# A change to a kernel

A Trainium2 kernel in Tile for eight cores. Each change is traced through the code before it is run; then its result is given, and at the end why.

## The inputs

From the reference program:

~~~python
D_MODEL = 1024
BATCH = 1
SEQ = 256
DEPTH = 1
D_MIX = D_MODEL
D_CONV = D_MIX // 2
D_ATTN = D_MIX - D_CONV
CONV_WIDTH = 3
ATTN_HEADS = 8
HEAD_DIM = D_ATTN // ATTN_HEADS
MOBA_BLOCK = 256
MOBA_TOPK = 3
Q_CHUNK = 128
D_PROJ = 3 * D_CONV + 3 * D_ATTN
PEER_HEADS = 8
PEER_NKEYS = 128
PEER_N = PEER_NKEYS * PEER_NKEYS
PEER_DKEY = 256
PEER_TOPK = 16
PEER_CHUNK = 128
EPS = 1e-6
NEG = -1e30
kernel_name = "hymba_conv_moba_peer_block"
_drawn_inputs = setup_float32
def setup_float32(seed: int = 0) -> dict:
    key = jax.random.key(0)
    ks = jax.random.split(key, 16)
    f32 = jnp.float32
    nrm = lambda k, shape, sc: jax.random.normal(k, shape, f32) * sc
    gain = lambda k, n: 1.0 + 0.02 * jax.random.normal(k, (DEPTH, n), f32)
    return {
        "x": jax.random.normal(ks[0], (BATCH, SEQ, D_MODEL), f32),
        "norm_mix_g": gain(ks[1], D_MODEL),
        "w_in": nrm(ks[2], (DEPTH, D_MODEL, D_PROJ), D_MODEL ** -0.5),
        "conv_w": nrm(ks[3], (DEPTH, CONV_WIDTH, D_CONV), CONV_WIDTH ** -0.5),
        "norm_conv_out_g": gain(ks[4], D_CONV),
        "norm_attn_out_g": gain(ks[5], D_ATTN),
        "w_out": nrm(ks[6], (DEPTH, D_MIX, D_MODEL), D_MIX ** -0.5),
        "norm_ffn_g": gain(ks[7], D_MODEL),
        "peer_w_query": nrm(ks[8], (DEPTH, D_MODEL, PEER_HEADS * PEER_DKEY), D_MODEL ** -0.5),
        "peer_sub_keys1": nrm(ks[9], (DEPTH, PEER_HEADS, PEER_NKEYS, PEER_DKEY // 2), (PEER_DKEY // 2) ** -0.5),
        "peer_sub_keys2": nrm(ks[10], (DEPTH, PEER_HEADS, PEER_NKEYS, PEER_DKEY // 2), (PEER_DKEY // 2) ** -0.5),
        "peer_down": nrm(ks[11], (DEPTH, PEER_N, D_MODEL), D_MODEL ** -0.5),
        "peer_up": nrm(ks[12], (DEPTH, PEER_N, D_MODEL), 0.5),
        "final_norm_g": 1.0 + 0.02 * jax.random.normal(ks[13], (D_MODEL,), f32),
    }
def setup_float32(seed=0):
    import zlib
    import numpy as np
    out = dict(_drawn_inputs(seed))
    spreads = {}
    factors = {}
    for name, (base, spread) in spreads.items():
        noise = np.random.default_rng([zlib.crc32(name.encode()), seed]).standard_normal(out[name].shape)
        drawn = base * np.exp(spread * noise) if base else spread * noise
        out[name] = __import__('jax').numpy.asarray(drawn.astype(out[name].dtype))
    for name, factor in factors.items():
        out[name] = (out[name] * factor).astype(out[name].dtype)
    return out
def setup_inputs():
    return {k: jnp.asarray(v).astype(jnp.bfloat16) for k, v in setup_float32(0).items()}
~~~

## The kernel

This version passes the check below.

~~~python
import numpy as np
from concourse import mybir, bass
G8 = [list(range(8))]
A = mybir.AluOpType
AF = mybir.ActivationFunctionType
BF = mybir.dt.bfloat16
F32 = mybir.dt.float32
U32 = mybir.dt.uint32
I32 = mybir.dt.int32
X = mybir.AxisListType.X
EPS = 1e-6
NEG = -1e30
def input_shard_spec():
    c = ("core_a", "core_b", "hbm")
    return {
        "conv_w": (None, None, c),
        "norm_ffn_g": (None, c),
        "norm_attn_out_g": (None, c),
        "norm_conv_out_g": (None, c),
        "w_out": (None, None, c),
        "peer_w_query": (None, None, c),
        "peer_sub_keys1": (None, c, None, None),
        "peer_sub_keys2": (None, c, None, None),
        "peer_down": (None, c, None),
        "peer_up": (None, c, None),
    }
def kernel(tc, ins, outs):
    nc = tc.nc
    V, S, P, T = nc.vector, nc.scalar, nc.gpsimd, nc.tensor
    out = outs[0]
    with tc.sbuf_pool(name="sb", bufs=1) as pool, tc.psum_pool(name="ps", bufs=2) as pp:
        def sb(name, shape, dt=BF, tag=None):
            return pool.tile(list(shape), dt, name=name, tag=tag or name)
        def psD(name="psd", dt=F32, n=512):
            return pp.tile([128, n], dt, name=name, tag="D")
        def psS(name="pss", dt=F32, n=512):
            return pp.tile([128, n], dt, name=name, tag="S")
        def psG(name="psg", dt=F32, n=512):
            return pp.tile([128, n], dt, name=name, tag="G")
        def psO(name="pso", dt=F32, n=512):
            return pp.tile([128, n], dt, name=name, tag="O")
        SY, DA = mybir.DependencyClass.Sync, mybir.DependencyReason.DATA
        def gate(later, first):
            tc.add_manual_dep(later.ins, first.ins.name, mybir.DependencyInfo(SY, DA), reason="pace the weight loads")
        xs = sb("xs", [128, 2, 1024], tag="t0")
        x = ins["x"][0]
        grow = sb("grow", [8, 128])
        for tt in range(2):
            (nc.sync, nc.scalar)[tt].dma_start(out=xs[:, tt, :], in_=x[tt * 128 : tt * 128 + 128, :])
        nc.scalar.dma_start(out=grow[:], in_=ins["norm_mix_g"][0].rearrange("(a b) -> a b", a=8))
        pid = nc.sync.partition_id()
        wi = ins["w_in"][0]
        w = sb("w", [128, 8, 6, 64], tag="t3")
        def load_w(s, base):
            nc.sync.dma_start(
                out=w[:, :, s, :],
                in_=wi[:, bass.ds(pid * 64 + base, 64)].rearrange("(a p) f -> p a f", p=128),
            )
        load_w(0, 1536)
        load_w(1, 2048)
        load_w(2, 512)
        load_w(3, 1024)
        load_w(5, 0)
        load_w(4, 2560)
        wo = sb("wo", [128, 8, 128], tag="gs1")
        wod = ins["w_out"][0]
        nc.sync.dma_start(out=wo[64:128], in_=wod[0:512, :].rearrange("(p a) f -> p a f", p=64))
        nc.sync.dma_start(out=wo[0:64], in_=wod[512:1024, :].rearrange("(p a) f -> p a f", p=64))
        keys = sb("keys", [128, 2, 128])
        nc.sync.dma_start(out=keys[:, 0, :], in_=ins["peer_sub_keys1"][0, 0])
        nc.sync.dma_start(out=keys[:, 1, :], in_=ins["peer_sub_keys2"][0, 0])
        by_dve = (8, 9, 10, 11, 12, 13, 14, 15)
        dn = [sb(f"dn{i}", [128, 1024]) for i in range(8)]
        dnx = sb("dnx", [128, 8, 4, 256])
        dt = {e: sb(f"dt{e}", [128, 4, 128], F32) for e in by_dve}
        dnd = ins["peer_down"][0].rearrange("(a p) f -> p a f", p=128)
        wq = sb("wq", [128, 8, 256], tag="t2")
        up = sb("up", [128, 16, 1024])
        upd = ins["peer_up"][0].rearrange("(a p) f -> p a f", p=128)
        def load_dn(i):
            return nc.sync.dma_start(out=dn[i][:], in_=dnd[:, i, :])
        def load_blocks(i0, i1):
            rows = ins["peer_down"][0][128 * i0 : 128 * i1, :].rearrange("(ea j) f -> j ea f", j=32)
            dst = dnx[:, i0 - 8 : i1 - 8].rearrange("p e a f -> p (e a) f")
            return [nc.sync.dma_start(out=dst[32 * c : 32 * c + 32], in_=rows[:, :, 256 * c : 256 * c + 256]) for c in range(4)]
        def load_up(i):
            return nc.sync.dma_start(out=up[:, 2 * i : 2 * i + 2, :], in_=upd[:, 2 * i : 2 * i + 2, :])
        for i in (0, 1, 2, 3, 4):
            load_dn(i)
        g1 = [load_dn(5), load_dn(6)] + [nc.sync.dma_start(out=wq[:], in_=ins["peer_w_query"][0].rearrange("(p n) f -> p n f", n=8))]
        g2 = load_blocks(8, 11) + [load_dn(7)] + load_blocks(11, 16) + [load_up(i) for i in (0, 1, 2, 3)]
        g3 = [load_up(i) for i in (4, 5)]
        gfin = sb("gfin", [128, 128])
        gfd = ins["final_norm_g"].rearrange("(b f) -> b f", b=8)
        for b in range(8):
            g3.append(nc.sync.dma_start(out=gfin[16 * b : 16 * b + 16], in_=gfd[b : b + 1].broadcast_to([16, 128])))
        dmat = sb("dmat", [128, 128], I32)
        P.iota(dmat[:], pattern=[[1, 128]], base=128, channel_multiplier=-1)
        blki = sb("blki", [16, 2, 128], I32)
        first = P.iota(blki[:], pattern=[[1, 2], [0, 128]], base=0, channel_multiplier=1)
        cw = sb("cw", [64, 3])
        gsm = sb("gsm", [128, 2])
        with tc.issue_after(first.ins):
            nc.gpsimd.dma_start(out=cw[:], in_=ins["conv_w"][0].rearrange("k c -> c k"))
            nc.gpsimd.dma_start(out=gsm[:, 0:1], in_=ins["norm_ffn_g"][0].unsqueeze(1))
            nc.gpsimd.dma_start(out=gsm[0:64, 1:2], in_=ins["norm_attn_out_g"][0].unsqueeze(1))
            nc.gpsimd.dma_start(out=gsm[64:128, 1:2], in_=ins["norm_conv_out_g"][0].unsqueeze(1))
        iow = sb("iow", [128, 4, 128], I32)
        P.iota(iow[:], pattern=[[0, 4], [1, 128]], base=0, channel_multiplier=0)
        iorep = sb("iorep", [128, 128, 8])
        P.iota(iorep[:], pattern=[[1, 128], [0, 8]], base=0, channel_multiplier=0, allow_small_or_imprecise_dtypes=True)
        every1 = sb("every1", [128, 8, 256])
        rows1 = sb("rows1", [16, 256])
        xg = sb("xg", [128, 8, 256])
        rows2 = sb("rows2", [8, 256])
        ev3 = sb("ev3", [128, 8, 96])
        ge = [[sb(f"ge{i}{h}", [128, 8, 128]) for h in range(2)] for i in range(2)]
        red = [[sb(f"red{i}{n}", [128, 8, 64]) for n in range(2)] for i in range(2)]
        parts = [(red[i][n], p0, p1) for i in range(2) for n in range(2) for p0, p1 in (((0, 96), (96, 128)) if i + n == 2 else ((0, 128),))]
        evf = [sb(f"evf{i}", [128, 1024]) for i in range(2)]
        xown = sb("xown", [128, 2, 128])
        bufs = [every1[0:64], every1[64:128], rows1, xg, rows2, xown, ev3, *ge[0], *ge[1]]
        bufs += [t[p0:p1] for t, p0, p1 in parts] + [evf[i][:, 512 * h : 512 * h + 512] for i in range(2) for h in range(2)]
        order = {mybir.EngineType.PE, mybir.EngineType.Activation, mybir.EngineType.DVE}
        with tc.collective(replica_groups=G8, shared_outs=[b[:] for b in bufs], sems=len(bufs)) as cc, tc.manual_schedule(engines=order):
            sems = list(cc.sems)
            def send(dst, src, **kw):
                s = sems.pop(0)
                inc = cc.remote_dma_broadcast_einops(dst, src, remote_sem=s, **kw)
                cc.wait_inc(s, inc, acquire=[dst])
            S.preload_act_table_set("natural_log_exp_and_others")
            wz = sb("wz", [128, 256])
            V.memset(wz[:], 0.0)
            def spin(n, ps=psO):
                wps = ps("wps")
                for i in range(n):
                    T.matmul(wps[:, 0:256], wz[:, 0:128], wz[:], start=True, stop=True)
            spin(11)
            onesf = sb("onesf", [128, 128], F32)
            V.memset(onesf[:], 1.0)
            eps = sb("eps", [128, 1], F32)
            V.memset(eps[:], EPS)
            onesb = sb("onesb", [128, 128])
            V.memset(onesb[:], 1.0)
            onec = sb("onec", [128, 1])
            V.memset(onec[:], 1.0)
            blk = sb("blk", [128, 2])
            V.memset(blk[:], 0.0)
            V.memset(blk[0:64, 0:1], 1.0)
            V.memset(blk[64:128, 1:2], 1.0)
            voff = sb("voff", [128, 2, 2], F32)
            V.memset(voff[:], 0.0)
            V.memset(voff[:, :, 0:1], 0.25)
            u = sb("u", [64, 256], F32)
            uh = sb("uh", [64, 258])
            ul = sb("ul", [64, 258])
            V.memset(uh[:, 0:2], 0.0)
            V.memset(ul[:, 0:2], 0.0)
            identf = sb("identf", [128, 128], F32)
            V.tensor_scalar(identf[:], dmat[:], 128.0, None, A.is_equal)
            ident = sb("ident", [128, 128])
            V.tensor_copy(ident[:], identf[:])
            cmask = sb("cmask", [128, 128])
            V.tensor_scalar(cmask[:], dmat[:], 128.0, NEG, A.is_gt, A.mult)
            d16 = sb("d16", [128, 128], I32)
            V.tensor_scalar(d16[:], dmat[:], 15, None, A.bitwise_and)
            m16 = sb("m16", [128, 128])
            V.tensor_scalar(m16[:], d16[:], 0.0, None, A.is_equal)
            ssq = sb("ssq", [128, 2], F32)
            xj = sb("xj", [128, 2, 1024], tag="av1")
            V.tensor_tensor_reduce(xj[:, 0, :], xs[:, 0, :], xs[:, 0, :], 1.0, 0.0, A.mult, A.add, ssq[:, 0:1])
            S.activation(xj[:, 1, :], xs[:, 1, :], AF.Square, accum_out=ssq[:, 1:2])
            lnc = sb("lnc", [128, 2], F32)
            rstd = sb("rstd", [128, 2], F32)
            rs8 = sb("rs8", [128, 2], F32)
            S.activation(lnc[:], ssq[:], AF.Ln, bias=eps[:], scale=1.0 / 1024)
            S.activation(rstd[:], lnc[:], AF.Exp, scale=-0.5)
            dg = sb("dg", [128, 2, 128], F32)
            xT = sb("xT", [128, 8, 256], tag="t1")
            gps = psS("gps", BF, 1024)
            gT = sb("gT", [128, 8], F32)
            pvs = [(psD, psG)[p % 2]("xtp", BF, 1024)[:, 0:512].rearrange("p (k t) -> p k t", k=2) for p in range(4)]
            for tt in range(2):
                if tt == 1:
                    T.transpose(gps[:, 0:8], grow[:], ident[0:8, 0:8])
                    V.tensor_copy(gT[:], gps[:, 0:8])
                for p in range(4):
                    for k in range(2):
                        T.transpose(pvs[p][:, k, tt * 128 : tt * 128 + 128], xs[:, tt, (2 * p + k) * 128 : (2 * p + k) * 128 + 128], ident[:])
            def evac(p):
                V.tensor_tensor(xT[:, 2 * p : 2 * p + 2, :], pvs[p], gT[:, 2 * p : 2 * p + 2].unsqueeze(2).broadcast_to([128, 2, 256]), A.mult)
            evac(0)
            for k in range(2):
                S.activation(xT[:, 2 + k, :], pvs[1][:, k, :], AF.Copy, scale=gT[:, 2 + k : 3 + k])
            evac(2)
            for tt in range(2):
                V.tensor_scalar(dg[:, tt, :], identf[:], rstd[:, tt : tt + 1], None, A.mult)
            evac(3)
            rps = psS("rps")
            qk = psO("qk")
            rx = sb("rx", [128, 256], F32)
            rx2 = sb("rx2", [128, 256], F32)
            for k in range(6):
                T.matmul(qk[:, 0:256], w[:, k, 0:2, :], xT[:, k, :], start=(k == 0), stop=False)
            T.matmul(rps[:, 0:256], onesf[:], dg[:].rearrange("p a t -> p (a t)"), start=True, stop=True)
            for k in range(6, 8):
                T.matmul(qk[:, 0:256], w[:, k, 0:2, :], xT[:, k, :], start=False, stop=(k == 7))
            S.activation(rx[:], rps[:, 0:256], AF.Copy)
            V.tensor_scalar(rs8[:], rstd[:], 0.125, None, A.mult)
            S.activation(rx2[:], rps[:, 0:256], AF.Square)
            chp = psD("chp")
            for k in range(8):
                T.matmul(chp[:, 0:256], w[:, k, 2:4, :], xT[:, k, :], start=(k == 0), stop=(k == 7))
            gf = sb("gf", [128, 2], F32)
            P.tensor_copy(gf[:], gsm[:])
            cwf = sb("cwf", [64, 3], F32)
            P.tensor_copy(cwf[:], cw[:])
            cdg = sb("cdg", [64, 3, 64])
            for k in range(3):
                P.tensor_scalar(cdg[:, k, :], identf[0:64, 0:64], cwf[:, k : k + 1], None, A.mult)
            pidg = nc.gpsimd.partition_id()
            xsl = sb("xsl", [128, 2, 128])
            P.tensor_copy(xsl[:], xs[:, :, bass.ds(pidg * 128, 128)])
            qT = sb("qT", [64, 256])
            kT = sb("kT", [64, 256])
            V.tensor_tensor(kT[:], qk[64:128, 0:256], rx[64:128, :], A.mult)
            V.tensor_copy(qT[:], qk[0:64, 0:256])
            hS = sb("hS", [64, 256], F32)
            V.tensor_tensor(hS[:], chp[64:128, 0:256], rx2[64:128, :], A.mult)
            mT = sb("mT", [128, 256])
            sq1 = sb("sq1", [128, 256])
            rmax = sb("rmax", [128, 2], F32)
            nb = sb("nb", [128, 2], F32)
            rsum = sb("rsum", [128, 2], F32)
            rinv = sb("rinv", [128, 2], F32)
            pr = sb("pr", [128, 2, 256])
            pn = sb("pn", [128, 2, 256])
            spt = [psG("sps0"), psO("sps1")]
            for qt in (1, 0):
                n = 128 * (qt + 1)
                sv = spt[qt][:, 0:n]
                T.matmul(sv, qT[:, qt * 128 : qt * 128 + 128], kT[:, 0:n], start=True, stop=False)
                T.matmul(spt[qt][:, n - 128 : n], ident[:], cmask[:], start=False, stop=True)
                V.reduce_max(rmax[:, qt : qt + 1], sv, axis=X)
                V.scalar_tensor_tensor(nb[:, qt : qt + 1], rmax[:, qt : qt + 1], -1.0, rs8[:, qt : qt + 1], A.mult, A.mult)
                S.activation(pr[:, qt, 0:n], sv, AF.Exp, bias=nb[:, qt : qt + 1], scale=rs8[:, qt : qt + 1], accum_out=rsum[:, qt : qt + 1])
            bps = psD("bps")
            for k in range(8):
                T.matmul(bps[0:64, 0:256], w[:, k, 5, :], xT[:, k, :], start=(k == 0), stop=(k == 7))
            vps = psS("vps")
            for tt in range(2):
                for k in range(8):
                    T.matmul(vps[:, tt * 64 : tt * 64 + 64], xT[:, k, tt * 128 : tt * 128 + 128], w[:, k, 4, :], start=(k == 0), stop=(k == 7))
            bR = sb("bR", [64, 256], F32)
            bS = sb("bS", [64, 256], F32)
            vv = sb("vv", [128, 2, 64])
            def norm_p(qt):
                n = 128 * (qt + 1)
                V.reciprocal(rinv[:, qt : qt + 1], rsum[:, qt : qt + 1])
                V.tensor_scalar(pn[:, qt, 0:n], pr[:, qt, 0:n], rinv[:, qt : qt + 1], None, A.mult)
            V.tensor_tensor(u[:], chp[0:64, 0:256], hS[:], A.mult)
            P.tensor_copy(uh[:, 2:258], u[:])
            norm_p(1)
            norm_p(0)
            V.tensor_tensor(ul[:, 2:258], u[:], uh[:, 2:258], A.subtract)
            S.activation(bR[:], bps[0:64, 0:256], AF.Copy)
            for tt in range(2):
                S.activation(vv[:, tt, :], vps[:, tt * 64 : tt * 64 + 64], AF.Copy, scale=rstd[:, tt : tt + 1])
            P.tensor_tensor(bS[:], bR[:], rx[0:64, :], A.mult)
            ptp = psO("ptp", BF, 1024)
            pT = sb("pT", [128, 384])
            yps = psS("yps")
            for k in range(3):
                T.matmul(yps[0:64, 0:256], cdg[:, k, :], uh[:, k : k + 256], start=(k == 0), stop=False)
            T.transpose(ptp[:, 128:256], pn[:, 1, 0:128], ident[:])
            T.transpose(ptp[:, 256:384], pn[:, 1, 128:256], ident[:])
            T.transpose(ptp[:, 0:128], pn[:, 0, 0:128], ident[:])
            V.tensor_copy(pT[:], ptp[:, 0:384])
            for k in range(3):
                T.matmul(yps[0:64, 0:256], cdg[:, k, :], ul[:, k : k + 256], start=False, stop=(k == 2))
            ops = psG("ops")
            T.matmul(ops[0:64, 0:256], vv[:, 0, :], pT[:, 0:256], start=True, stop=False)
            T.matmul(ops[0:64, 128:256], vv[:, 1, :], pT[:, 256:384], start=False, stop=True)
            y3 = sb("y3", [64, 256], F32)
            V.scalar_tensor_tensor(mT[64:128, :], yps[0:64, 0:256], gf[64:128, 1:2], bS[:], A.mult, A.mult)
            send(every1[64:128], mT[64:128, :], repeat="R (q b) f -> S (R q) b f", sizes={"q": 8})
            V.tensor_tensor(y3[:], yps[0:64, 0:256], bS[:], A.mult)
            S.activation(mT[0:64, :], ops[0:64, 0:256], AF.Copy, scale=gf[0:64, 1:2])
            send(every1[0:64], mT[0:64, :], repeat="R (q b) f -> S (R q) b f", sizes={"q": 8})
            S.activation(sq1[0:64, :], ops[0:64, 0:256], AF.Square)
            S.activation(sq1[64:128, :], y3[:], AF.Square)
            def tr_pe(e, ps=psO):
                tp = ps("tp", BF, 1024)
                for k in range(8):
                    T.transpose(tp[:, k * 128 : k * 128 + 128], dn[e][:].rearrange("p (m n) -> p n m", n=8)[:, k], ident[:])
                return e, tp
            def tr_cp(h, eng):
                e, tp = h
                if eng is S:
                    S.activation(dn[e][:], tp[:], AF.Copy)
                else:
                    V.tensor_copy(dn[e][:], tp[:])
            def tr(e, eng):
                tr_cp(tr_pe(e), eng)
            h0, h1 = tr_pe(0), tr_pe(1)
            r1p = psS("r1p")
            r1m = T.matmul(r1p[0:2, 0:256], blk[:], sq1[:], start=True, stop=True)
            r1 = sb("r1", [2, 256])
            V.tensor_copy(r1[:], r1p[0:2, 0:256])
            for d in g1:
                gate(d, r1m)
            send(rows1[:], r1[:], repeat="R p f -> S (R p) f")
            blkj = sb("blkj", [16, 2, 128], I32)
            V.tensor_scalar(blkj[:], blki[:], 1, None, A.bitwise_and)
            blk16 = sb("blk16", [16, 2, 128])
            V.tensor_scalar(blk16[:], blkj[:], 0.0, None, A.is_equal)
            ktp = psG("ktp", BF, 1024)
            kyT = sb("kyT", [128, 2, 128])
            for hf in range(2):
                T.transpose(ktp[:, hf * 128 : hf * 128 + 128], keys[:, hf, :], ident[:])
            V.tensor_copy(kyT[:].rearrange("p a b -> p (a b)"), ktp[:, 0:256])
            tr_cp(h0, V)
            tr_cp(h1, S)
            pC, pA = psG("pC"), psG("pA")
            def proj(p, ps, tt, r):
                sl = slice(tt * 128, tt * 128 + 128)
                T.matmul(p[:, sl], every1[ps, r, sl], wo[ps, r, :], start=(r == 0), stop=(r == 7))
            at, cv = slice(0, 64), slice(64, 128)
            for r in range(8):
                proj(pC, cv, 0, r)
            pidv = nc.vector.partition_id()
            selc = sb("selc", [128, 16])
            V.tensor_copy(selc[:], ident[:, bass.ds(pidv * 16, 16)])
            def rms_bcast(name, sp, shape, count, dt=F32):
                ln = sb(name + "l", shape, F32, tag="lnr")
                r = sb(name, shape, dt)
                S.activation(ln[:], sp, AF.Ln, bias=eps[:], scale=1.0 / count)
                S.activation(r[:], ln[:], AF.Exp, scale=-0.5)
                return r
            s1 = psS("s1")
            for tt in range(2):
                T.matmul(s1[:, 2 * tt : 2 * tt + 2], rows1[:, tt * 128 : tt * 128 + 128], blk16[:, :, 0], start=True, stop=True)
            r4 = rms_bcast("r4", s1[:, 0:4], [128, 4], 512)
            for r in range(8):
                proj(pC, cv, 1, r)
                proj(pA, at, 0, r)
            for r in range(8):
                proj(pA, at, 1, r)
            tC = sb("tC", [128, 2, 128], F32)
            x1 = sb("x1", [128, 2, 128], F32)
            for dst, p, q, add in ((tC, pC, 1, xsl), (x1, pA, 0, tC)):
                for tt in range(2):
                    V.scalar_tensor_tensor(dst[:, tt, :], p[:, tt * 128 : tt * 128 + 128], r4[:, 2 * tt + q : 2 * tt + q + 1], add[:, tt, :], A.mult, A.add)
            h2_ = tr_pe(2)
            x1g = sb("x1g", [128, 256])
            xtp = [psG("x1t0"), psO("x1t1")]
            for tt in range(2):
                T.transpose(xtp[tt][:, 0:128], x1[:, tt, :], identf[:])
            S.activation(x1g[:, 0:128], xtp[0][:, 0:128], AF.Copy, scale=gf[:, 0:1])
            V.tensor_scalar(x1g[:, 128:256], xtp[1][:, 0:128], gf[:, 0:1], None, A.mult)
            send(xg[:], x1g[:], repeat="R (q b) f -> S (R q) b f", sizes={"q": 16})
            sq2 = sb("sq2", [128, 2, 128])
            r2c = sb("r2c", [128, 2])
            with nc.allow_low_precision(reason="summed in fp32, rounded once"):
                for tt in range(2):
                    S.activation(sq2[:, tt, :], x1[:, tt, :], AF.Square, accum_out=r2c[:, tt : tt + 1])
            x1s = sb("x1s", [128, 2, 128])
            P.tensor_copy(x1s[:], x1[:])
            h3, h4 = tr_pe(3, psD), tr_pe(4, psD)
            tr_cp(h2_, V)
            r2p = psS("r2p")
            for tt in range(2):
                r2m = T.matmul(r2p[0:1, tt * 128 : tt * 128 + 128], r2c[:, tt : tt + 1], ident[:], start=True, stop=True)
            r2 = sb("r2", [1, 256])
            V.tensor_copy(r2[:], r2p[0:1, 0:256])
            for d in g2:
                gate(d, r2m)
            send(rows2[:], r2[:], repeat="R p f -> S (R p) f")
            send(xown[:], x1s[:], repeat=None, rearrange="R (S p) a f -> S (R p) a f", sizes={"p": 16})
            h5, h6 = tr_pe(5), tr_pe(6)
            tr_cp(h3, S)
            tr_cp(h4, V)
            tr_cp(h5, S)
            tr_cp(h6, V)
            qr = sb("qr", [128, 2, 256])
            ql = sb("ql", [128, 2, 256])
            s2p = psS("s2p")
            rcp = psS("rcp")
            scp = psS("scp")
            qp = [psG("qp") for hf in range(2)]
            for k in range(8):
                if k == 2:
                    T.matmul(s2p[:, 0:256], onesb[0:8, :], rows2[:], start=True, stop=True)
                T.matmul(qp[0][:, 0:256], wq[:, k, 0:128], xg[:, k, :], start=(k == 0), stop=(k == 7))
            for k in range(8):
                T.matmul(qp[1][:, 0:256], wq[:, k, 128:256], xg[:, k, :], start=(k == 0), stop=(k == 7))
            for tt in range(2):
                T.matmul(rcp[:, tt : tt + 1], rows2[:, tt * 128 : tt * 128 + 128], onesb[0:8, 0:1], start=True, stop=True)
            rf = rms_bcast("rf", s2p[:, 0:256], [128, 256], 1024, BF)
            h2 = sb("h2", [128, 8, 256])
            def mk_h2(h, eng=V):
                eng.tensor_tensor(h2[:, 2 * h : 2 * h + 2, :], xg[:, 2 * h : 2 * h + 2, :], rf[:].unsqueeze(1).broadcast_to([128, 2, 256]), A.mult)
            S.activation(qr[:, 0, :], qp[0][:, 0:256], AF.Copy)
            mk_h2(3, P)
            mk_h2(0)
            V.tensor_tensor(ql[:, 0, :], qp[0][:, 0:256], qr[:, 0, :], A.subtract)
            mk_h2(1)
            S.activation(qr[:, 1, :], qp[1][:, 0:256], AF.Copy)
            rfc = rms_bcast("rfc", rcp[:, 0:2], [128, 2], 1024)
            S.preload_act_table_set("gelu_and_others")
            mk_h2(2)
            V.tensor_tensor(ql[:, 1, :], qp[1][:, 0:256], qr[:, 1, :], A.subtract)
            sE = sb("sE", [128, 4, 128], F32)
            tmp = sb("tmp", [128, 4, 128], F32)
            vt = sb("vt", [128, 2, 2, 16], F32)
            def scores():
                for hf in range(2):
                    for tt in range(2):
                        i = tt * 2 + hf
                        T.matmul(scp[:, i * 128 : i * 128 + 128], qr[:, hf, tt * 128 : tt * 128 + 128], kyT[:, hf, :], start=True, stop=False)
                        T.matmul(scp[:, i * 128 : i * 128 + 128], ql[:, hf, tt * 128 : tt * 128 + 128], kyT[:, hf, :], start=False, stop=True)
            gel = sb("gel", [128, 16, 256])
            def down(e2, hook=None, at=(1, 0)):
                dp = psD("dp")
                for e in range(2):
                    i = 2 * e2 + e
                    for k in range(8):
                        if hook and (e, k) == at:
                            hook()
                        if i in by_dve:
                            lhs = dt[i][:].bitcast(BF).rearrange("p k (m s) -> p k s m", s=2)[:, k // 2, k % 2]
                        else:
                            lhs = dn[i][:, k * 128 : k * 128 + 128]
                        T.matmul(dp[:, e * 256 : e * 256 + 256], lhs, h2[:, k, :], start=(k == 0), stop=(k == 7))
                S.activation(gel[:, 2 * e2 : 2 * e2 + 2, :].rearrange("p a b -> p (a b)"), dp[:], AF.Gelu)
            def tr_dve(e, bits=range(8)):
                for i0, n in ((0, 8),) if len(bits) == 8 else ((i, 1) for i in bits):
                    a0, a1, k0, k1 = (0, 4, 0, 4) if n == 8 else (i0 // 2, i0 // 2 + 1, i0 % 2 * 2, i0 % 2 * 2 + 2)
                    src = dnx[:, e - 8, a0:a1].bitcast(F32).rearrange("p a (j k) -> p a k j", k=4)[:, :, k0:k1]
                    V.transpose(dt[e][:].rearrange("p k (a j) -> p a k j", a=4)[:, a0:a1, k0:k1], src)
            fill = [(e, i) for e in (9, 10) for i in range(8)]
            def gap():
                e, i = fill.pop(0)
                tr_dve(e, [i])
            hT = [sb(f"hT{i}", [128, 16, 128]) for i in range(2)]
            av, bv, gs = [None] * 2, [None] * 2, [None] * 2
            def pick_rows(tt):
                slp = psS("slp")
                for q in range(3):
                    lhs = ev3[:].rearrange("p r (k z) -> p (r k) z", z=6)[:, :, tt * 3 + q]
                    T.matmul(slp[:, q * 16 : q * 16 + 16], lhs, selc[:], start=True, stop=True)
                hk = sb(f"hk{tt}", [128, 3, 16])
                V.tensor_copy(hk[:].rearrange("p a b -> p (a b)"), slp[:, 0:48])
                return hk
            eq1 = {}
            def one_hots(tt, hk, h, steps="beV"):
                if av[tt] is None:
                    av[tt] = sb(f"av{tt}", [128, 2, 128, 8], tag=("t1", "av1")[tt])
                    bv[tt] = sb(f"bv{tt}", [128, 2, 128, 8], tag=("t0", "t2")[tt])
                bc = lambda q: hk[:, q, 8 * h : 8 * h + 8].unsqueeze(1).broadcast_to([128, 128, 8])
                for step in steps:
                    if step == "b":
                        V.tensor_tensor(bv[tt][:, h], iorep[:], bc(1), A.is_equal)
                    if step == "e":
                        eq1[tt, h] = sb(f"eq1{tt}{h}", [128, 128, 8], tag=f"eq1{h}")
                        V.tensor_tensor(eq1[tt, h][:], iorep[:], bc(0), A.is_equal)
                    if step in "VP":
                        {"V": V, "P": P}[step].tensor_tensor(av[tt][:, h], eq1[tt, h][:], bc(2), A.mult)
            def spread(tt, h, engs):
                if gs[tt] is None:
                    gs[tt] = sb(f"gs{tt}", [128, 2, 128, 8], tag=("t3", "gs1")[tt])
                for j4, eng in enumerate(engs):
                    gp = (psO if (tt, h) == (0, 1) else psG)("gp")
                    for j in range(4):
                        jj = 4 * j4 + j
                        T.matmul(gp[:, j * 128 : j * 128 + 128], bv[tt][:, h, :, jj], av[tt][:, h, :, jj], start=True, stop=True)
                    dst = gs[tt][:, h, :, 4 * j4 : 4 * j4 + 4].rearrange("p i j -> p j i")
                    src = gp[:].rearrange("p (j i) -> p j i", j=4)
                    if eng is V:
                        cp = V.tensor_copy(dst, src)
                    else:
                        cp = S.activation(dst, src, AF.Copy)
                send(ge[tt][h][:], gs[tt][:, h].rearrange("p (s a) j -> p s (a j)", s=8), rearrange="R p S f -> S p R f")
                return cp
            down(0, scores)
            tr(7, S)
            down(1)
            tr_dve(8)
            V.scalar_tensor_tensor(
                sE[:].rearrange("p a b -> p (a b)").bitcast(U32),
                scp[:].bitcast(U32), 0xFFFFFF80, iow[:].rearrange("p a b -> p (a b)").bitcast(U32),
                A.bitwise_and, A.bitwise_or,
            )
            for tt in range(2):
                for hf in range(2):
                    i = tt * 2 + hf
                    V.max(vt[:, tt, hf, 0:8], sE[:, i, :])
            for tt in range(2):
                for hf in range(2):
                    i = tt * 2 + hf
                    V.match_replace(tmp[:, i, :], vt[:, tt, hf, 0:8], sE[:, i, :], -3.0e38)
            for tt in range(2):
                for hf in range(2):
                    i = tt * 2 + hf
                    V.max(vt[:, tt, hf, 8:16], tmp[:, i, :])
            cd = sb("cd", [128, 2, 2, 16], U32)
            V.tensor_scalar(cd[:, :, 0, :], vt[:, :, 0, :].bitcast(U32), 0x7F, 7, A.bitwise_and, A.logical_shift_left)
            V.tensor_scalar(cd[:, :, 1, :], vt[:, :, 1, :].bitcast(U32), 0x7F, None, A.bitwise_and)
            vs = sb("vs", [128, 2, 2, 16], F32)
            for tt in range(2):
                V.tensor_scalar(vs[:, tt], vt[:, tt], rfc[:, tt : tt + 1], None, A.mult)
            gap()
            vmo = sb("vmo", [128, 2, 2], F32)
            V.tensor_tensor(vmo[:], vs[:, :, :, 0], voff[:], A.add)
            gap()
            vd = sb("vd", [128, 4, 16], F32)
            V.tensor_tensor(vd[:], vs[:].rearrange("p a b k -> p (a b) k"), vmo[:].rearrange("p a b -> p (a b)").unsqueeze(2).broadcast_to([128, 4, 16]), A.subtract)
            NC = 76
            cand = sb("cand", [128, 2, NC], F32)
            code = sb("code", [128, 2, NC], U32)
            vd4 = vd[:].rearrange("p (a b) k -> p a b k", a=2)
            off = 0
            for k0, k1, n2 in ((0, 1, 16), (1, 4, 8), (4, 16, 3)):
                n1 = k1 - k0
                sh = [128, 2, n1, n2]
                for eng, dst, src, op in ((V, cand, vd4, A.add), (P, code, cd[:], A.add)):
                    eng.tensor_tensor(
                        dst[:, :, off : off + n1 * n2].rearrange("p a (b c) -> p a b c", b=n1),
                        src[:, :, 0, k0:k1].unsqueeze(3).broadcast_to(sh),
                        src[:, :, 1, 0:n2].unsqueeze(2).broadcast_to(sh),
                        op,
                    )
                off += n1 * n2
            gap()
            gap()
            gap()
            cm = sb("cm", [128, 2, NC], F32)
            V.scalar_tensor_tensor(cm[:].bitcast(U32), cand[:].bitcast(U32), 0xFFFFC000, code[:], A.bitwise_and, A.bitwise_or)
            gap()
            cm2 = sb("cm2", [128, 2, NC], F32)
            tv = sb("tv", [128, 2, 16], F32)
            for tt in range(2):
                V.max(tv[:, tt, 0:8], cm[:, tt, :])
            for tt in range(2):
                V.match_replace(cm2[:, tt, :], tv[:, tt, 0:8], cm[:, tt, :], -3.0e38)
            for tt in range(2):
                V.max(tv[:, tt, 8:16], cm2[:, tt, :])
            gap()
            pk = sb("pk", [128, 16, 2, 3])
            tb = sb("tb", [128, 2, 16], F32)
            V.tensor_scalar(tb[:].bitcast(U32), tv[:].bitcast(U32), 0xFFFFC000, 0x2000, A.bitwise_and, A.bitwise_or)
            gap()
            dd = sb("dd", [128, 2, 16], F32)
            V.tensor_tensor(dd[:], tb[:], tb[:, :, 0:1].broadcast_to([128, 2, 16]), A.subtract)
            th = sb("th", [128, 2, 16], F32)
            S.activation(th[:], dd[:], AF.Tanh, scale=0.5)
            ci = sb("ci", [128, 2, 2, 16], U32)
            V.tensor_scalar(ci[:, :, 0, :], tv[:].bitcast(U32), 7, 0x7F, A.logical_shift_right, A.bitwise_and)
            V.tensor_scalar(ci[:, :, 1, :], tv[:].bitcast(U32), 0x7F, None, A.bitwise_and)
            gap()
            V.tensor_copy(pk[:, :, :, 0:2].rearrange("p k a q -> p a q k"), ci[:])
            den = sb("den", [128, 2, 16], F32)
            V.tensor_scalar(den[:], th[:], -1.0, 1.0, A.mult, A.add)
            gap()
            rden = sb("rden", [128, 2, 16], F32)
            V.reciprocal(rden[:], den[:])
            gap()
            ee = sb("ee", [128, 2, 16], F32)
            V.scalar_tensor_tensor(ee[:], th[:], 1.0, rden[:], A.add, A.mult)
            gap()
            zz = sb("zz", [128, 2], F32)
            V.reduce_sum(zz[:], ee[:], axis=X)
            gap()
            rz = sb("rz", [128, 2], F32)
            V.reciprocal(rz[:], zz[:])
            gap()
            pki = V.tensor_tensor(pk[:, :, :, 2].rearrange("p k a -> p a k"), ee[:], rz[:].unsqueeze(2).broadcast_to([128, 2, 16]), A.mult)
            for d in g3:
                gate(d, pki)
            send(ev3[:], pk[:].rearrange("p k a q -> p (k a q)"), repeat="R p f -> S p R f")
            while fill:
                gap()
            for e in (11, 12, 13):
                tr_dve(e)
            down(2)
            down(3)
            down(4)
            hks = []
            down(5, lambda: hks.extend((pick_rows(0), pick_rows(1))), (0, 4))
            one_hots(0, hks[0], 0, "ePb")
            one_hots(0, hks[0], 1)
            tr_dve(14)
            def both_halves():
                spread(0, 0, (S, S))
                cp = spread(0, 1, (S, V))
                for i in (6, 7):
                    gate(load_up(i), cp)
            down(6, both_halves, (1, 4))
            tr_dve(15)
            def gate_rows(tt, q, h):
                V.tensor_tensor(
                    hT[tt][:, 4 * q : 4 * q + 4, :].rearrange("p a (r h j) -> p a r h j", r=8, h=2)[:, :, :, h],
                    gel[:, 4 * q : 4 * q + 4, tt * 128 : tt * 128 + 128].rearrange("p a (r h j) -> p a r h j", r=8, h=2)[:, :, :, h],
                    ge[tt][h][:].rearrange("p r (a j) -> p a r j", a=16)[:, 4 * q : 4 * q + 4],
                    A.mult,
                )
            down(7)
            for h in range(2):
                for q in range(3):
                    gate_rows(0, q, h)
            for h in range(2):
                gate_rows(0, 3, h)
            one_hots(1, hks[1], 0)
            one_hots(1, hks[1], 1)
            S.preload_act_table_set("natural_log_exp_and_others")
            ob = [sb(f"ob{tt}", [128, 1024]) for tt in range(2)]
            fo = [sb(f"fo{tt}", [128, 128]) for tt in range(2)]
            fp, fl = [None] * 2, [None] * 2
            def up_mm(tt, n, hook=None, at=9, hook2=None):
                if tt == 1 and n == 1:
                    upv = up[:].rearrange("p e (b n f) -> p e n b f", b=8, n=2)
                    for c, (b0, b1) in enumerate(((0, 6), (6, 8))):
                        po = (psO, psG)[c](f"poz{c}")
                        m, c0, c1 = 64 * (b1 - b0), 512 + 64 * b0, 512 + 64 * b1
                        for e in range(16):
                            T.matmul(po[:, 0:m], hT[tt][:, e, :], upv[:, e, n, b0:b1, :], start=(e == 0), stop=(e == 15))
                            if hook and c == 0 and e == 12:
                                hook()
                        if c == 0:
                            S.activation(ob[tt][:, c0:c1], po[:, 0:m], AF.Copy)
                        else:
                            V.tensor_copy(ob[tt][:, c0:c1], po[:, 0:m])
                        send(red[tt][n][16 * b0 : 16 * b1], ob[tt][:, c0:c1], rearrange="R (S p) (b f) -> S (b p) R f", sizes={"p": 16, "b": b1 - b0})
                    return
                po = (psO, psD)[tt](f"po{tt}{n}")
                for e in range(16):
                    T.matmul(po[:], hT[tt][:, e, :], up[:, e, :].rearrange("p (b n f) -> p n b f", b=8, n=2)[:, n], start=(e == 0), stop=(e == 15))
                    if hook and e == at:
                        hook()
                    if hook2 and e == 15:
                        hook2()
                V.tensor_copy(ob[tt][:, n * 512 : n * 512 + 256], po[:, 0:256])
                S.activation(ob[tt][:, n * 512 + 256 : n * 512 + 512], po[:, 256:512], AF.Copy)
                send(red[tt][n][:], ob[tt][:, n * 512 : n * 512 + 512], rearrange="R (S p) (b f) -> S (b p) R f", sizes={"p": 16, "b": 8})
            def total(tt, n):
                if n == 0:
                    fp[tt] = psS("fp")
                dst = fp[tt][:, n * 64 : n * 64 + 64]
                if tt == 1 and n == 1:
                    T.matmul(dst, ident[:], xown[:, tt, n * 64 : n * 64 + 64], start=True, stop=False)
                    for r in range(8):
                        T.matmul(dst, ident[:], red[tt][n][:, r, :], start=False, stop=(r == 7))
                else:
                    fs = sb(f"fs{tt}{n}", [128, 64], F32)
                    V.reduce_sum(fs[:], red[tt][n][:].rearrange("p r f -> p f r"), axis=X)
                    V.tensor_tensor(dst, fs[:], xown[:, tt, n * 64 : n * 64 + 64], A.add)
            def squares(tt):
                fsq = sb(f"fsq{tt}", [128, 1])
                fj = sb(f"fj{tt}", [128, 128])
                with nc.allow_low_precision(reason="summed in fp32, rounded once"):
                    S.activation(fj[:], fp[tt][:, 0:128], AF.Square, accum_out=fsq[:])
                return fsq
            def finish(tt, fsq):
                fr = psS("fr")
                T.matmul(fr[:, 0:1], m16[:], fsq[:], start=True, stop=True)
                fl = sb(f"fl{tt}", [128, 1], F32)
                frs = sb(f"frs{tt}", [128, 1], F32)
                S.activation(fl[:], fr[:, 0:1], AF.Ln, bias=eps[:], scale=1.0 / 1024)
                S.activation(frs[:], fl[:], AF.Exp, scale=-0.5)
                V.scalar_tensor_tensor(fo[tt][:], fp[tt][:, 0:128], frs[:, 0:1], gfin[:], A.mult, A.mult)
                for h in range(2):
                    send(evf[tt][:, 512 * h : 512 * h + 512], fo[tt][64 * h : 64 * h + 64, :], repeat="R (b p) f -> S (R p) (b f)", sizes={"p": 16, "b": 4})
                for h in range(2):
                    nc.sync.dma_start(out=out[0, tt * 128 : tt * 128 + 128, 512 * h : 512 * h + 512], in_=evf[tt][:, 512 * h : 512 * h + 512])
            up_mm(0, 0, lambda: spread(1, 0, (S, S)), 13)
            def last_half():
                spread(1, 1, (V, S))
                for h in range(2):
                    for q in range(4):
                        gate_rows(1, q, h)
            up_mm(0, 1, last_half, 2)
            fsqs = []
            def first_half():
                total(0, 0)
                total(0, 1)
                fsqs.append(squares(0))
            up_mm(1, 0, first_half)
            finish(0, fsqs[0])
            up_mm(1, 1, lambda: total(1, 0))
            spin(4)
            total(1, 1)
            finish(1, squares(1))
~~~

## The check

Each version is built for the chip and then run in the instruction-level simulator with its race detector on. The run must end, and the outputs must be finite and agree with the reference within bounds. A version can fail by a data race, a semaphore race, a deadlock, NaN or inf, wrong values, a read of memory that it has not written, or a refusal by the build. The simulator fills memory that was never written with NaN and refuses most reads of bytes that still belong to an earlier tile. Tile gives a tile its slot at its first write; tiles of one tag take their slots in the order in which the code first writes them, while other ready work may be reordered; a deadlock over slots is found when the kernel is built.

## Change 1, to the kernel above

~~~diff
--- before.py
+++ after.py
@@ -218,15 +218,14 @@
             cdg = sb("cdg", [64, 3, 64])
             for k in range(3):
                 P.tensor_scalar(cdg[:, k, :], identf[0:64, 0:64], cwf[:, k : k + 1], None, A.mult)
-            pidg = nc.gpsimd.partition_id()
-            xsl = sb("xsl", [128, 2, 128])
-            P.tensor_copy(xsl[:], xs[:, :, bass.ds(pidg * 128, 128)])
             qT = sb("qT", [64, 256])
             kT = sb("kT", [64, 256])
             V.tensor_tensor(kT[:], qk[64:128, 0:256], rx[64:128, :], A.mult)
             V.tensor_copy(qT[:], qk[0:64, 0:256])
             hS = sb("hS", [64, 256], F32)
             V.tensor_tensor(hS[:], chp[64:128, 0:256], rx2[64:128, :], A.mult)
+            P.tensor_tensor(u[:], chp[0:64, 0:256], hS[:], A.mult)
+            P.tensor_copy(uh[:, 2:258], u[:])
             mT = sb("mT", [128, 256])
             sq1 = sb("sq1", [128, 256])
             rmax = sb("rmax", [128, 2], F32)
@@ -247,6 +246,9 @@
             bps = psD("bps")
             for k in range(8):
                 T.matmul(bps[0:64, 0:256], w[:, k, 5, :], xT[:, k, :], start=(k == 0), stop=(k == 7))
+            yps = psS("yps")
+            for k in range(3):
+                T.matmul(yps[0:64, 0:256], cdg[:, k, :], uh[:, k : k + 256], start=(k == 0), stop=False)
             vps = psS("vps")
             for tt in range(2):
                 for k in range(8):
@@ -258,26 +260,24 @@
                 n = 128 * (qt + 1)
                 V.reciprocal(rinv[:, qt : qt + 1], rsum[:, qt : qt + 1])
                 V.tensor_scalar(pn[:, qt, 0:n], pr[:, qt, 0:n], rinv[:, qt : qt + 1], None, A.mult)
-            V.tensor_tensor(u[:], chp[0:64, 0:256], hS[:], A.mult)
-            P.tensor_copy(uh[:, 2:258], u[:])
+            V.tensor_tensor(ul[:, 2:258], u[:], uh[:, 2:258], A.subtract)
             norm_p(1)
             norm_p(0)
-            V.tensor_tensor(ul[:, 2:258], u[:], uh[:, 2:258], A.subtract)
             S.activation(bR[:], bps[0:64, 0:256], AF.Copy)
             for tt in range(2):
                 S.activation(vv[:, tt, :], vps[:, tt * 64 : tt * 64 + 64], AF.Copy, scale=rstd[:, tt : tt + 1])
             P.tensor_tensor(bS[:], bR[:], rx[0:64, :], A.mult)
+            pidg = nc.gpsimd.partition_id()
+            xsl = sb("xsl", [128, 2, 128])
+            P.tensor_copy(xsl[:], xs[:, :, bass.ds(pidg * 128, 128)])
             ptp = psO("ptp", BF, 1024)
             pT = sb("pT", [128, 384])
-            yps = psS("yps")
-            for k in range(3):
-                T.matmul(yps[0:64, 0:256], cdg[:, k, :], uh[:, k : k + 256], start=(k == 0), stop=False)
             T.transpose(ptp[:, 128:256], pn[:, 1, 0:128], ident[:])
             T.transpose(ptp[:, 256:384], pn[:, 1, 128:256], ident[:])
+            for k in range(3):
+                T.matmul(yps[0:64, 0:256], cdg[:, k, :], ul[:, k : k + 256], start=False, stop=(k == 2))
             T.transpose(ptp[:, 0:128], pn[:, 0, 0:128], ident[:])
             V.tensor_copy(pT[:], ptp[:, 0:384])
-            for k in range(3):
-                T.matmul(yps[0:64, 0:256], cdg[:, k, :], ul[:, k : k + 256], start=False, stop=(k == 2))
             ops = psG("ops")
             T.matmul(ops[0:64, 0:256], vv[:, 0, :], pT[:, 0:256], start=True, stop=False)
             T.matmul(ops[0:64, 128:256], vv[:, 1, :], pT[:, 256:384], start=False, stop=True)
~~~

### Trace

1. The diff, hunk by hunk.
 - Hunk 1a: removes `pidg`, `xsl` and its `P.tensor_copy` from before the q/k evacuation.
 - Hunk 1b: adds `P.tensor_tensor(u[:], chp[0:64, 0:256], hS[:], A.mult)` and `P.tensor_copy(uh[:, 2:258], u[:])` right after `hS`. Buffers: `chp` (pool tag D), `hS`, `u`, `uh`.
 - Hunk 2: moves `yps = psS("yps")` and the three `uh` matmuls between the `bps` and `vps` matmuls (tag S, bufs 2).
 - Hunk 3: drops `V.tensor_tensor(u...)` and the old `uh` copy; moves the `ul` subtraction before `norm_p(1)`; puts `pidg`/`xsl` after `bS`; moves the `ul` matmuls between the transposes.

2. Operands of the new Pool multiply. `P` is bound by `V, S, P, T = nc.vector, nc.scalar, nc.gpsimd, nc.tensor`, so `P.tensor_tensor` is a GpSimd instruction. Its first input is `chp[0:64, 0:256]`. `chp = psD("chp")`, and `psD` returns `pp.tile([128, n], dt, name=name, tag="D")`, with `pp` from `tc.psum_pool(name="ps", bufs=2)`. The operand is therefore in PSUM. Is there an SBUF copy under that name? The only writer of `chp` is `T.matmul(chp[:, 0:256], w[:, k, 2:4, :], xT[:, k, :], ...)`, and TensorE writes PSUM only. No rebinding occurs.

3. Is that legal? The Trainium skill's page on PSUM states that GpSimd has neither a read nor a write port there, and that any GpSimd op with a PSUM operand fails the BIR verifier of the compiler back end. The engine is named explicitly, not through `nc.any`, so nothing reroutes the operation to VectorE. The remaining operands, `hS` [64, 256] F32 and `u` [64, 256] F32, are SBUF and match in shape. The fault is the PSUM operand alone, and it is independent of schedule.

4. Other Pool instructions, for contrast. `P.tensor_copy(uh[:, 2:258], u[:])` reads `u` (SBUF) and writes 256 of 258 columns; `V.memset(uh[:, 0:2], 0.0)` covers 0 and 1. `P.tensor_tensor(bS[:], bR[:], rx[0:64, :], A.mult)` reads `bR`, which `S.activation(bR[:], bps[0:64, 0:256], AF.Copy)` brought out of PSUM first. `xsl` reads `xs` in SBUF. These close as legal operands.

5. Tag S slots with `yps` earlier. First-write order was `gps`, `rps`, `vps`, `yps`, `r1p`; now `gps`, `rps`, `yps`, `vps`, `r1p`. `yps` takes the slot of `gps`, last read by `V.tensor_copy(gT[:], gps[:, 0:8])`, long finished. `vps` takes the slot of `rps`, whose readers are the two `S.activation` into `rx` and `rx2`, both before it. `yps` is read last by `V.tensor_tensor(y3[:], ...)` and `vps` by the `S.activation` into `vv`; both precede the `r1p` matmul, so a slot is free for `r1p`. No cycle in this.

6. Could the PE order form a cycle? The `uh` matmuls need `uh`, hence `u`, hence `hS` and `chp`; `hS` is DVE work before the scores. `cdg` comes from Pool operations earlier in its queue. The transposes of `pn[:, 1, ...]` need `norm_p(1)`, and the `ul` matmuls need `ul`, which needs `u` and `uh` only. All of these precede their readers in the manual order.

7. Accumulation bits of `yps`. The group opens at `start=(k == 0)` with `uh` and stays open across the `vps` matmuls and two transposes, closing at `ul`, k = 2. `vps` occupies the other S tile, `ptp` is tag O, so neither starts a group in the bank of `yps`. Live PSUM tiles never share a bank, so the partial sum is kept.

8. Reads of moved names. `xsl` is first read in `add[:, tt, :]` for `tC`, after the new position. `xs` has tag "t0", reused by `bv[0]` (`tag=("t0", "t2")[tt]`), whose first write is in `one_hots(0, ...)`, far after the moved copy. `u` has its own tag and is written before both its readers. `ul` columns 0:2 come from `V.memset(ul[:, 0:2], 0.0)`. Nothing unwritten is met.

9. Weighing. The reordering of `yps`, `ul` and `xsl` holds: slots, group bits and sources all have closing lines. The multiply put on GpSimd does not: it reads `chp` from PSUM, which that engine cannot reach, and the check for it falls at build time, ahead of any simulated run. The expected result is a refusal over that instruction, certain on every schedule. The small remaining doubt is whether the build in use applies that check.

Verdict before the run: the build refuses it (chance of passing: 3 in 100).

### Result

The version was refused by the build.

~~~text
ValueError: I-332 (InstTensorTensor): ins[0], tensor 'chp_309', is in PSUM, which the Pool engine (nc.gpsimd) cannot read or write, and the compiler refuses it. Issue this instruction on nc.vector or nc.scalar, or give it a tensor in SBUF
~~~

## Trying a fix

Steps 2 and 3 found this fault: ins[0] of the refused InstTensorTensor, 'chp_309', is the PSUM tile of the new Pool multiply into `u`. A repair has to issue that multiply on VectorE, in its new early place.

~~~diff
--- before.py
+++ after.py
@@ -225,5 +225,5 @@
             hS = sb("hS", [64, 256], F32)
             V.tensor_tensor(hS[:], chp[64:128, 0:256], rx2[64:128, :], A.mult)
-            P.tensor_tensor(u[:], chp[0:64, 0:256], hS[:], A.mult)
+            V.tensor_tensor(u[:], chp[0:64, 0:256], hS[:], A.mult)
             P.tensor_copy(uh[:, 2:258], u[:])
             mT = sb("mT", [128, 256])
~~~

VectorE reads PSUM, and `chp` is the only PSUM input. The multiply stands after `hS` in DVE order and waits for nothing later; the Pool copy then feeds `uh`, and `yps` and `ul` follow without a cycle. The risk is a second fault behind the build error, in the open `yps` group or the slots of tag S. Its bank is its own and both earlier S tiles are finished, so a pass is much likelier. Chance of passing: 94 in 100.

The patched version passed the check.

The run confirms that the multiply on VectorE cures the fault for the check and that the reordering builds and runs with it; the patched version was not run on a chip, and no run tested a moved hunk alone. "A repair has to issue that multiply on VectorE" is too strong: a ScalarE copy of `chp` into SBUF could feed Pool. The patch gives up the product's move to Pool.

## Why change 1 failed

The rule that decides is the one the message and the Trainium skill's PSUM page share: GpSimd cannot read or write PSUM, so a build refuses any of its instructions with an operand there, whatever the schedule. Before the change `V.tensor_tensor(u[:], chp[0:64, 0:256], hS[:], A.mult)` ran on VectorE, which may read PSUM, and Pool only copied `u` into `uh`, both in SBUF.

On a chip. The build refuses this version, so no program exists and nothing reaches a chip.

The trace in hindsight. Steps 2 and 3 decided it, and they hold. The result settles the doubt left in step 9, whether this build applies the check. Step 6 ends too broadly: `order` holds only PE, Activation and DVE, so the Pool operations that write `cdg` and `uh` are not in the manual order, and their data dependencies put them before their readers. The refusal did not test the closings in steps 5 to 8, on the tag S slots, the open `yps` group and the moved `xsl`. The patched version keeps those moves, with S tiles first written as `gps`, `rps`, `yps`, `vps`, `r1p` over two slots, and its pass agrees with them.

To carry over. When an instruction is put on `P`, trace every operand, inputs and output alike, to the pool that made its tile. If one lies in PSUM, either issue the instruction on VectorE or ScalarE, where one of them can do it, or let Pool work in SBUF only, with VectorE or ScalarE copying a PSUM input into SBUF before it or its result into PSUM after it.
